# A change to a kernel

A Trainium2 kernel in Tile for eight cores. Each change is traced through the code before it is run; then its result is given, and at the end why.

## The inputs

From the reference program:

~~~python
D_MODEL = 1024
BATCH = 1
SEQ = 256
DEPTH = 2
GRID_W = 64
CTX_LEN = 256
ROPE_THETA = 10000.0
NORM_EPS = 1e-6
LB_FLOOR = 1e-30
Q_BLOCK = 128
CHUNK = 64
DA_HEADS = 4
DA_QK_DIM = 64
DA_V_DIM = 2 * DA_QK_DIM
HG_HEADS = 4
HG_K_DIM = 64
HG_V_DIM = 64
GD_HEADS = 4
GD_K_DIM = 64
GD_V_DIM = 64
GD_CONV = 3
FFN_CONV = 3
D_FF = 2816
DA_QK_W = DA_HEADS * 2 * DA_QK_DIM
DA_V_W = DA_HEADS * DA_V_DIM
HG_K_W = HG_HEADS * HG_K_DIM
HG_V_W = HG_HEADS * HG_V_DIM
GD_K_W = GD_HEADS * GD_K_DIM
GD_V_W = GD_HEADS * GD_V_DIM
MIX_W = DA_V_W + HG_V_W + GD_V_W
IN_SPLIT = (DA_QK_W, DA_QK_W, DA_V_W, HG_K_W, HG_V_W, 2 * HG_K_W, HG_V_W,
            2 * GD_K_W + GD_V_W, 2 * GD_HEADS, 2 * GD_HEADS, GD_V_W)
IN_COLS = sum(IN_SPLIT)
F32 = jnp.float32
kernel_name = "hybrid_diffattn_hgrn2_gdn_convffn_dit"
_drawn_inputs = setup_float32
def setup_float32(seed: int = 0) -> dict:
    key = jax.random.key(0)
    ks = jax.random.split(key, 24)
    def nrm(k, shape, s):
        return jax.random.normal(k, shape, F32) * s
    dt = jnp.exp(jax.random.uniform(ks[15], (DEPTH, 2, GD_HEADS), F32, math.log(1e-3), math.log(1e-1)))
    return {
        'x': nrm(ks[0], (BATCH, SEQ, D_MODEL), 1.0),
        'c': nrm(ks[1], (BATCH, D_MODEL), 1.0),
        'ctx': nrm(ks[2], (BATCH, CTX_LEN, D_MODEL), 1.0),
        'c_ctx': nrm(ks[3], (D_MODEL,), 1.0),
        'ada_w': nrm(ks[4], (DEPTH, D_MODEL, 6 * D_MODEL), 0.5 * D_MODEL ** -0.5),
        'ada_b': nrm(ks[5], (DEPTH, 6 * D_MODEL), 0.01),
        'norm_g': 1.0 + nrm(ks[6], (DEPTH, 4, D_MODEL), 0.02),
        'w_in': nrm(ks[7], (DEPTH, D_MODEL, IN_COLS), D_MODEL ** -0.5),
        'w_out': nrm(ks[8], (DEPTH, MIX_W, D_MODEL), MIX_W ** -0.5),
        'da_lambda': nrm(ks[9], (DEPTH, 4, DA_QK_DIM), 0.1),
        'da_subln_g': 1.0 + nrm(ks[10], (DEPTH, DA_V_DIM), 0.02),
        'hg_lb_logits': nrm(ks[11], (DEPTH, 2, HG_K_W), 0.1),
        'hg_norm_g': 1.0 + nrm(ks[12], (DEPTH, HG_V_DIM), 0.02),
        'gd_conv_w': nrm(ks[13], (DEPTH, GD_CONV, 2 * GD_K_W + GD_V_W), GD_CONV ** -0.5),
        'gd_a_log': jnp.log(jax.random.uniform(ks[14], (DEPTH, 2, GD_HEADS), F32, 1.0, 16.0)),
        'gd_dt_bias': dt + jnp.log(-jnp.expm1(-dt)),
        'gd_norm_g': 1.0 + nrm(ks[16], (DEPTH, GD_V_DIM), 0.02),
        'ffn_w_up': nrm(ks[17], (DEPTH, D_MODEL, 2 * D_FF), D_MODEL ** -0.5),
        'ffn_conv_w': nrm(ks[18], (DEPTH, FFN_CONV, 2 * D_FF), FFN_CONV ** -0.5),
        'ffn_conv_b': nrm(ks[19], (DEPTH, 2 * D_FF), 0.01),
        'ffn_w_down': nrm(ks[20], (DEPTH, D_FF, D_MODEL), D_FF ** -0.5),
    }
def setup_float32(seed=0):
    import zlib
    import numpy as np
    out = dict(_drawn_inputs(seed))
    spreads = {}
    factors = {'norm_g': 2.873,
     'da_lambda': 4.228,
     'da_subln_g': 8.0,
     'hg_lb_logits': 8.0,
     'hg_norm_g': 8.0,
     'gd_norm_g': 8.0,
     'ffn_conv_b': 8.0}
    for name, (base, spread) in spreads.items():
        noise = np.random.default_rng([zlib.crc32(name.encode()), seed]).standard_normal(out[name].shape)
        drawn = base * np.exp(spread * noise) if base else spread * noise
        out[name] = jnp.asarray(drawn.astype(out[name].dtype))
    for name, factor in factors.items():
        out[name] = (out[name] * factor).astype(out[name].dtype)
    return out
def setup_inputs():
    return {k: jnp.asarray(v).astype(jnp.bfloat16) for k, v in setup_float32(0).items()}
~~~

## The kernel

This version passes the check below. Parts that the changes do not touch are left out, as marked.

~~~python
import math
from contextlib import ExitStack
import numpy as np
import ml_dtypes
import concourse.bass as bass
from concourse import mybir
BF = mybir.dt.bfloat16
F32 = mybir.dt.float32
U8 = mybir.dt.uint8
AF = mybir.ActivationFunctionType
OP = mybir.AluOpType
AX = mybir.AxisListType
G8 = [list(range(8))]
EPS = 1e-6
LEV = [1, 2, 4, 8, 16, 32, 64]
FT = [(0, 128), (128, 128), (256, 96)]
def input_shard_spec():
    ax = ("core_a", "core_b", "hbm")
    return {
        "ada_w": (None, None, ax),
        "ada_b": (None, ax),
        "ffn_w_down": (None, ax, None),
    }
def _tables():
# ... lines 25 to 27 left out
    PM = np.zeros((2, 128, 2, 256), np.float32)
    PN = np.zeros((2, 128, 2, 256), np.float32)
    PL = np.zeros((2, 128, 2, 256), np.float32)
# ... lines 31 to 67 left out
    for R in range(8):
# ... lines 69 to 88 left out
def kernel(tc, ins, outs):
    nc = tc.nc
    V, A, PE, PO, SP = nc.vector, nc.scalar, nc.tensor, nc.gpsimd, nc.sync
# ... lines 92 to 101 left out
    ):
        region = ExitStack()
        region.enter_context(tc.manual_schedule(engines={mybir.EngineType.SP, mybir.EngineType.Pool}))
        ET = mybir.EngineType
        MIX_ENG = {ET.SP}
        cnt = [0]
        def nm(s):
            cnt[0] += 1
            return f"{s}_{cnt[0]}"
        NB = {"A": 2, "X": 2, "H": 2, "D": 1, "G": 1}
        cyc = [0]
        def stream(st):
            if st is None:
                cyc[0] += 1
                st = "AXHDAXHG"[cyc[0] % 8]
            return st
        def ps(st=None):
            st = stream(st)
            return pp.tile([128, 512], F32, name=nm("ps"), tag="ps" + st, bufs=NB[st])
        def psb(st=None):
            st = stream(st)
            return pp.tile([128, 1024], BF, name=nm("psb"), tag="ps" + st, bufs=NB[st])
        def T(shape, dt=BF, name="t", pool=None, tag=None):
            return (pool or ap).tile(shape, dt, name=nm(name), tag=tag or name)
        def mm(out, lhsT, rhs, start=True, stop=True):
            return PE.matmul(out, lhsT, rhs, start=start, stop=stop)
        cond = cp.tile([16, 128], BF, name="cond")
        SP.dma_start(out=cond[0:8, :], in_=ins["c"][0].rearrange("(k p) -> k p", p=128))
        SP.dma_start(out=cond[8:16, :], in_=ins["c_ctx"][:].rearrange("(k p) -> k p", p=128))
        xo = ap.tile([128, 512], BF, name="xo_in", tag="send")
# ... lines 132 to 138 left out
        tb = cp.tile([128, 2048], BF, name="tb")
        A.dma_start(out=tb[:, 1536:1792], in_=tabs["tb"][0, :, 1536:1792])
        ident = tb[:, 1536:1664]
        adaw = []
        def load_ada(l):
            w = wp.tile([128, 8, 768], BF, name=f"adaw{l}", tag="adaw")
            for hf in range(2):
                SP.dma_start(
                    out=w[:, hf * 4:hf * 4 + 4, :],
                    in_=ins["ada_w"][l].rearrange("(k p) n -> p k n", p=128)[:, hf * 4:hf * 4 + 4, :])
            adaw.append(w)
        load_ada(0)
        adab = cp.tile([12, 128], BF, name="adab")
        SP.dma_start(out=adab[:], in_=ins["ada_b"][:, :].rearrange("l (j p) -> (l j) p", p=128))
        ngr = cp.tile([64, 128], BF, name="ngr")
        SP.dma_start(out=ngr[:], in_=ins["norm_g"][:, :, :].rearrange("l m (k p) -> (l m k) p", p=128))
        W = [dict() for _ in range(2)]
        def gated(tile_el, src_el):
            V.tensor_copy(tile_el, src_el)
        def load_in(l):
            wi = ins["w_in"][l].rearrange("(k p) n -> p k n", p=128)
            wa = wp.tile([128, 8, 128], BF, name=f"wa{l}", tag="wa")
            wr = wp.tile([128, 8, 128], BF, name=f"wr{l}", tag="wr")
            wg = wp.tile([128, 8, 192], BF, name=f"wg{l}", tag="wg")
            wb = wp.tile([128, 8, 322], BF, name=f"wb{l}", tag="wb")
            wab = wp.tile([128, 8, 16], BF, name=f"wab{l}", tag="wab")
# ... lines 165 to 172 left out
        def load_qk(l):
            wi = ins["w_in"][l].rearrange("(k p) n -> p k n", p=128)
            for j in range(2):
                SP.dma_start(out=W[l]["wa"][:, :, j * 64:j * 64 + 64], in_=wi[:, :, bass.ds(pid * 64 + 512 * j, 64)])
        def load_gate(l):
            wi = ins["w_in"][l].rearrange("(k p) n -> p k n", p=128)
            wgate = wp.tile([128, 8, 512], BF, name=f"wgate{l}", tag="wgate")
            SP.dma_start(out=wgate[:, :, 0:256], in_=wi[:, :, 2560:2816])
            SP.dma_start(out=wgate[:, :, 256:512], in_=wi[:, :, 3600:3856])
            W[l].update(wgate=wgate)
        def load_wo(l, dep=None):
            wo = wp.tile([128, 8, 1024], BF, name=f"wo{l}", tag="wo")
            if dep is not None:
                gated(wo[0:1, 0, 0:1], dep)
            SP.dma_start(out=wo[:, 0:4, :], in_=ins["w_out"][l, 0:512].rearrange("(k p) n -> p k n", p=128))
            for q in range(2):
                SP.dma_start(out=wo[q * 64:q * 64 + 64, 4:8, :], in_=ins["w_out"][l, 512 + q * 256:768 + q * 256].rearrange("(k p) n -> p k n", p=64))
            W[l].update(wo=wo)
        def load_ffn(l, dep=None):
            wu = wp.tile([128, 8, 704], BF, name=f"wu{l}", tag="wu")
            wd = wp.tile([128, 3, 1024], BF, name=f"wd{l}", tag="wd")
            if dep is not None:
                gated(wu[0:1, 0, 0:1], dep)
                gated(wd[0:1, 0, 0:1], dep)
            up = ins["ffn_w_up"][l].rearrange("(k p) n -> p k n", p=128)
            for j in range(2):
                SP.dma_start(out=wu[:, :, j * 352:j * 352 + 352], in_=up[:, :, bass.ds(pid * 352 + 2816 * j, 352)])
            for i, (o, n) in enumerate(FT):
                SP.dma_start(out=wd[0:n, i, :], in_=ins["ffn_w_down"][l, o:o + n, :])
            W[l].update(wu=wu, wd=wd)
        fcr = cp.tile([8, 2, 352], BF, name="fcr")
        gcr = cp.tile([6, 3, 64], BF, name="gcr")
        tf = cp.tile([128, 514], F32, name="tf")
        tu = cp.tile([128, 1344], U8, name="tu")
# ... lines 207 to 215 left out
        lpb = cp.tile([128, 2, 256], BF, name="lpb")
        lbl = cp.tile([128, 2, 64], BF, name="lbl")
        gdab = cp.tile([128, 2, 2], BF, name="gdab")
        hgd = cp.tile([128, 2, 128], BF, name="hgd")
        dan = cp.tile([64, 2, 128], BF, name="dan")
        D = SP.dma_start
# ... lines 222 to 247 left out
        mhalf = cp.tile([128, 16], F32, name="mhalf")
        PO.memset(mhalf[:], -0.5)
        epst = cp.tile([128, 1], F32, name="epst")
        V.memset(epst[:], EPS)
        def rsqrt(out, in_, n, scale):
            A.activation(in_, in_, AF.Ln, scale=scale, bias=epst[0:n])
            return A.activation(out, in_, AF.Exp, scale=-0.5)
        def use_set(name, after):
            with tc.issue_after(after.ins):
                return A.preload_act_table_set(name)
        LNEXP, SILU = "natural_log_exp_and_others", "silu_and_others"
        wz = cp.tile([128, 256], BF, name="wz")
        V.memset(wz[:], 0.0)
        def warm(n, width=256):
            p = ps()
            for _ in range(n):
                mm(p[:, 0:width], wz[:, 0:128], wz[:, 0:width])
# ... lines 265 to 271 left out
        condT = cp.tile([128, 2, 8], BF, name="condT")
        V.tensor_copy(condT[:].rearrange("p w k -> p (w k)"), p0[:, 0:16])
        adabT = cp.tile([128, 12], F32, name="adabT")
        V.tensor_copy(adabT[:], p0[:, 16:28])
        ngT = cp.tile([128, 2, 4, 8], F32, name="ngT")
        V.tensor_copy(ngT[:].rearrange("p l m k -> p (l m k)"), p0[:, 32:96])
        modT = {}
        GS, SHF, GB = {}, {}, {}
        def cond_steps(l):
            pt = ps("G")
            for j in range(6):
                for k in range(8):
                    mm(pt[:, j * 2:j * 2 + 2], adaw[l][:, k, j * 128:j * 128 + 128], condT[:, :, k], start=(k == 0), stop=(k == 7))
                yield
            mymod = cp.tile([128, 6, 2], F32, name=f"mymod{l}")
            V.tensor_tensor(mymod[:], pt[:, 0:12].rearrange("p (j w) -> p j w", w=2),
                            adabT[:, l * 6:l * 6 + 6].unsqueeze(2).to_broadcast([128, 6, 2]), OP.add)
            yield
            ev = cp.tile([128, 8, 12], F32, name=f"modT{l}")
            with tc.collective(replica_groups=G8, shared_outs=[ev[:]], sems=1) as cc:
                (recv,) = cc.sems
                inc = cc.remote_dma_broadcast_einops(ev[:], mymod[:].rearrange("p j w -> p (j w)"), remote_sem=recv, repeat="R p c -> S p R c")
                cc.wait_inc(recv, inc, acquire=[ev[:]])
            modT[l] = ev
        def mod_consts(l):
            for st in range(2):
                gs = cp.tile([128, 4, 2, 2], F32, name=f"gs{l}{st}")
                sh = cp.tile([128, 4, 2, 2], F32, name=f"sh{l}{st}")
                for g in range(2):
                    gq = slice(g * 4, g * 4 + 4)
                    V.scalar_tensor_tensor(gs[:, :, g, :], mod(l, 3 * st + 1)[:, gq, :], 1.0, ngT[:, l, 2 * st, gq].unsqueeze(2).to_broadcast([128, 4, 2]), OP.add, OP.mult)
                    V.tensor_copy(sh[:, :, g, :], mod(l, 3 * st)[:, gq, :])
                GS[l, st] = gs[:].rearrange("p q g w -> p (q g) w")
                SHF[l, st] = sh[:].rearrange("p q g w -> p (q g) w")
        def mod(l, m):
            return modT[l][:].rearrange("p r (j w) -> p (r j) w", w=2)[:, m * 8:m * 8 + 8, :]
        def gate_rows(l, st):
            nw = 2 - l
            n2 = 64 * nw
            g = T([128, 8, 2], F32, "gtmp", tp)
            V.tensor_tensor(g[:], mod(l, 3 * st + 2), ngT[:, l, 2 * st + 1, :].unsqueeze(2).to_broadcast([128, 8, 2]), OP.mult)
            gb = T([128, 4, 128], BF, "gbtmp", tp)
            for hf in range(2):
                PO.tensor_copy(gb[:, :, hf * nw * 32:(hf + 1) * nw * 32].rearrange("p q (w t) -> p q w t", w=nw),
                               g[:, hf * 4:hf * 4 + 4, 0:nw].unsqueeze(3).to_broadcast([128, 4, nw, 32]))
            yield
            pt = psb("G")
            for k in range(4):
                PE.transpose(pt[0:n2, k * 128:k * 128 + 128], gb[:, k, 0:n2], ident[:])
            yield
            r = cp.tile([n2, 512], BF, name=f"gate{l}{st}")
            A.copy(r[:], pt[0:n2, 0:512])
            GB[l, st] = r
            yield
        xr = ap.tile([128, 512], F32, name="xr")
        V.tensor_copy(xr[:], xo[:])
        pair = {}
        for n in (64, 32):
            pr = cp.tile([2 * n, 2, n], F32, name=f"pair{n}")
            for g in range(2):
                V.tensor_tensor(pr[:, g, :], ident[0:2 * n, 0:n], ident[0:2 * n, n:2 * n], OP.add)
            pair[n] = pr
        def row_rsqrt(ss, n, first=False):
            n2 = 2 * n
            p = ps("D")
            mm(p[0:n2, 0:1], pair[n][:].rearrange("p g t -> p (g t)"), ss)
            rs = T([128, 1], F32, "rs", tp)
            tot = T([128, 1], F32, "tot", tp)
            if first:
                V.tensor_scalar(tot[0:n2], p[0:n2, 0:1], 1.0 / 1024, EPS, OP.mult, OP.add)
                return rs, PO.tensor_tensor(rs[0:n2], tot[0:n2], mhalf[0:n2, 0:1], OP.pow)
            A.activation(tot[0:n2], p[0:n2, 0:1], AF.Ln, scale=1.0 / 1024, bias=epst[0:n2])
            return rs, A.activation(rs[0:n2], tot[0:n2], AF.Exp, scale=-0.5)
        def norm_part(x, n, first=False):
            n2 = 2 * n
            ss = T([128, 1], F32, "ss", tp)
            junk = T([128, 512], BF, "junk", tag="KE")
            A.activation(junk[0:n2], x[0:n2], AF.Square, accum_out=ss[0:n2])
            rs, last = row_rsqrt(ss[0:n2], n, first)
            if not first:
                use_set(SILU, last)
            xn = T([128, 512], BF, "xn", tag="QE")
            V.tensor_scalar(xn[0:n2], x[0:n2], rs[0:n2], None, OP.mult)
            pt = psb("D")
            for k in range(4):
                PE.transpose(pt[:, k * n2:k * n2 + n2], xn[0:n2, k * 128:k * 128 + 128], ident[0:n2, 0:n2])
            return pt
        def mod_gather(l, st, n, name, pt, tag):
            ho = T([128, 8, 64], BF, name + "o", tp)
            nw = n // 32
            tmp = T([128, 512], F32, "modtmp", tag="lab")
            bw = lambda a: a[:, :, 0:nw].unsqueeze(3).to_broadcast([128, 8, nw, 32])
            kw = lambda a: a.rearrange("p (k w t) -> p k w t", k=8, w=nw)
            V.tensor_tensor(kw(tmp[:, 0:8 * n]), kw(pt[:, 0:8 * n]), bw(GS[l, st]), OP.mult)
            hov = ho[:].rearrange("p k t -> p (k t)")[:, 0:8 * n]
            V.tensor_tensor(kw(hov), kw(tmp[:, 0:8 * n]), bw(SHF[l, st]), OP.add)
            hov = hov.rearrange("p (k t) -> p k t", k=8)
            hT = T([128, 2, 8, 8, 32], BF, name, tag=tag)
            with tc.collective(replica_groups=G8, shared_outs=[hT[:]], sems=nw) as cc:
                for w_ in range(nw):
                    inc = cc.remote_dma_broadcast_einops(hT[:, w_], hov[:, :, w_ * 32:w_ * 32 + 32], remote_sem=cc.sems[w_], repeat="R p k t -> S p k R t")
                for w_ in range(nw):
                    cc.wait_inc(cc.sems[w_], inc, acquire=[hT[:, w_]])
            return hov, hT
        def conv3(pv, w, n, ncol, out, bias=None):
            if bias is None:
                A.activation(out, pv, AF.Copy, scale=w(1))
            else:
                A.activation(out, pv, AF.Identity, scale=w(1), bias=bias)
            s = ncol // 256
            o3 = out.rearrange("p (s t) -> p s t", s=s)
            p3 = pv.rearrange("p (s t) -> p s t", s=s)
            V.scalar_tensor_tensor(o3[:, :, 1:256], p3[:, :, 0:255], w(0), o3[:, :, 1:256], OP.mult, OP.add)
            V.scalar_tensor_tensor(o3[:, :, 0:255], p3[:, :, 1:256], w(2), o3[:, :, 0:255], OP.mult, OP.add)
        xn0 = norm_part(xr, 64, True)
        for _ in cond_steps(0):
            pass
        mod_consts(0)
        hown0, hTt0 = mod_gather(0, 0, 64, "hT", xn0, "bigA")
        load_more(hown0[0:1, 0, 0:1])
        p1 = psb()
        PE.transpose(p1[:, 64:70], gcr[:].rearrange("r q e -> r (q e)")[:, 0:128], ident[0:6, 0:6])
        for b in range(2):
            PE.transpose(p1[b * 64:b * 64 + 64, 70:76], gcr[:, 2, :], ident[0:6, 0:6])
        gcw = cp.tile([128, 2, 6], F32, name="gcw")
        V.tensor_copy(gcw[:, 0, :], p1[:, 64:70])
        V.tensor_copy(gcw[:, 1, :], p1[:, 70:76])
        expA = cp.tile([128, 2], F32, name="expA")
        dtb = cp.tile([128, 2], F32, name="dtb")
        V.tensor_copy(dtb[:], gdab[:, :, 1])
        id4 = cp.tile([128, 4, 128], BF, name="id4")
        PO.tensor_copy(id4[:], ident.unsqueeze(1).to_broadcast([128, 4, 128]))
        region.close()
        region.enter_context(tc.manual_schedule(engines={mybir.EngineType.SP}))
        lc = {}
        def late_consts():
            sms, prs = [], []
            for l in range(2):
                pr = T([128, 2, 64], F32, "lampr", tp)
                v = lpb[:, l, :].rearrange("p (a b e) -> p a b e", a=2, b=2)
                V.tensor_tensor(pr[:], v[:, :, 0, :], v[:, :, 1, :], OP.mult)
                sm = T([128, 2], F32, "lamsm", tp)
                V.tensor_reduce(sm[:], pr[:], AX.X, OP.add)
                sms.append(sm)
            e01 = T([128, 2, 64], F32, "e01")
            mxl = T([128, 64], F32, "mxl")
            V.tensor_tensor(mxl[:], lbl[:, 0, :], lbl[:, 1, :], OP.max)
            for l in range(2):
                V.tensor_tensor(e01[:, l, :], lbl[:, l, :], mxl[:], OP.subtract)
            yield
            for l in range(2):
                A.activation(sms[l][:], sms[l][:], AF.Exp)
            A.activation(e01[:], e01[:], AF.Exp)
            p1 = psb("G")
            for i, (o, n) in enumerate(FT):
                for g in range(2):
                    PE.transpose(p1[0:n, (i * 2 + g) * 8:(i * 2 + g) * 8 + 8], fcr[:, g, o:o + n], ident[0:8, 0:8])
            yield
            coef = []
            for l in range(2):
                lam_init = 0.8 - 0.6 * math.exp(-0.3 * l)
                lam = T([128, 1], F32, "lam", tp)
                V.tensor_tensor(lam[:], sms[l][:, 0:1], sms[l][:, 1:2], OP.subtract)
                V.tensor_scalar(lam[:], lam[:], lam_init, None, OP.add)
                cf = cp.tile([128, 1], F32, name=f"coef{l}")
                V.scalar_tensor_tensor(cf[:], lam[:], dsel[:, 1:2], dsel[:, 0:1], OP.mult, OP.add)
                coef.append(cf)
            lc["coef"] = coef
            yield
            sme = T([128, 64], F32, "sme")
            V.tensor_tensor(sme[:], e01[:, 0, :], e01[:, 1, :], OP.add)
            V.reciprocal(sme[:], sme[:])
            lb1 = cp.tile([128, 64], F32, name="lb1")
            V.tensor_tensor(lb1[:], e01[:, 1, :], sme[:], OP.mult)
            lc["lb1m"] = cp.tile([128, 64], F32, name="lb1m")
            V.tensor_scalar(lc["lb1m"][:], lb1[:], -1.0, 1.0, OP.mult, OP.add)
            lc["lb1f"] = cp.tile([128, 64], F32, name="lb1f")
            V.tensor_scalar(lc["lb1f"][:], lb1[:], 1e-30, None, OP.max)
            yield
            fcw = cp.tile([128, 3, 2, 8], F32, name="fcw")
            V.memset(fcw[:], 0.0)
            for i, (o, n) in enumerate(FT):
                V.tensor_copy(fcw[0:n, i].rearrange("p g r -> p (g r)"), p1[0:n, i * 16:i * 16 + 16])
            lc["fcw"] = fcw
        for l in range(2):
            w = W[l]
            lam_init = 0.8 - 0.6 * math.exp(-0.3 * l)
            hown, hTt = (hown0, hTt0) if l == 0 else mod_gather(l, 0, 64, "hT", norm_part(xr, 64), "bigA")
            hP = hTt[:].rearrange("p w k r t -> p k w (r t)")
            hN = hTt[:].rearrange("p w k r (c i) -> p k w c r i", c=2)
            KM = [(k % 2) * 4 + k // 2 for k in range(8)]
            if l == 1:
                load_ffn(1, hTt[0:1, 0, 0, 0, 0:1])
            with (tc.issue_after(svi.ins) if l else ExitStack()):
                for j in range(4):
                    PO.tensor_copy(w["wr"][:, :, j * 32:j * 32 + 32], w["wa"][:, :, (j ^ 1) * 32:(j ^ 1) * 32 + 32])
                PO.tensor_copy(w["wb"][:, :, 320:322].unsqueeze(3), w["wab"][:].rearrange("p k (a x) -> p k a x", a=2)[:, :, :, bass.ds(d * 4 + h, 1)])
            pA, pR, pG1, pG2 = ps("D"), ps("G"), ps("H"), ps("H")
            nat = lambda t, n, m=512: t[0:n, 0:m].rearrange("p (c r i) -> p c r i", r=8, i=16)
# ... lines 471 to 514 left out
            V.tensor_tensor(kT[:, 0:256], t1[64:128], t2[64:128], OP.add)
            A.activation(qn_(1), pv_(pA[0:64, 256:512]), AF.Copy, scale=0.125)
            A.activation(kT[:, 256:512], pA[64:128, 256:512], AF.Copy)
            nown = 64 if l == 0 else 32
            n2 = 2 * nown
            send = T([128, 8, 128], BF, "send")
            chs = [0, 1, 2, 3] if l == 0 else [0, 1]
            nch = len(chs)
            blks = range(nch // 2)
            oo = T([128, 4, 128], BF, "oo")
            gate = T([128, 4, 128], F32, "gate")
            vh = lambda c: xt[:, c, 192:256]
            r3 = lambda t: t.rearrange("p (c t) -> p c t", c=2)
            gb_ = lambda t, c: t[(c // 2) * 64:(c // 2) * 64 + 64, (c % 2) * 128:(c % 2) * 128 + 128]
            cs = lambda t, c, n=128: t[:, c * n:c * n + n]
            bc = lambda a: a.unsqueeze(2).to_broadcast([128, 4, 64])
            def hg_steps():
                lf = T([128, 4, 64], F32, "lf")
# ... lines 533 to 535 left out
                KS = float(2.0 ** 40)
# ... lines 537 to 565 left out
                def flip(srcs, mat):
                    p = ps("H")
                    for b in range(2):
                        jobs = [(src, j) for src in srcs for j in range(2)]
                        for n_, (src, j) in enumerate(jobs):
                            mm(p[b * 64:b * 64 + 64, 0:256], src[:, b * 2 + j, :], mat[:, j, :], start=(n_ == 0), stop=(n_ == len(jobs) - 1))
                    return p
# ... lines 573 to 580 left out
                E = T([128, 9, 256], F32, "E")
                hb2 = r3(hb[:])
                def e_ops(lo, hi):
                    for li in range(lo, hi):
                        B = LEV[li]
                        v = lambda t: t.rearrange("p (n u x) -> p n u x", u=2, x=B)
                        bv, ev = v(hb[:]), v(E[:, li, :])
                        ref = bv[:, :, 0, B - 1:B].to_broadcast([128, 128 // B, B])
                        V.tensor_tensor(ev[:, :, 0, :], ref, bv[:, :, 0, :], OP.subtract)
                        PO.tensor_tensor(ev[:, :, 1, :], bv[:, :, 1, :], ref, OP.subtract)
                Eb = T([128, 9, 256], BF, "Eb")
                QE = T([128, 8, 256], BF, "QE")
                KE = T([128, 8, 256], BF, "KE")
                bl = lambda a, n: a[:].unsqueeze(1).to_broadcast([128, n, 256])
                el = T([128, 2], F32, "el")
                HS = T([128, 4, 128], BF, "HS")
# ... lines 597 to 617 left out
                def ke_ops(lo, hi):
                    V.tensor_tensor(KE[:, lo:hi, :], Eb[:, lo:hi, :], bl(hk, hi - lo), OP.mult)
                    h7 = min(hi, 7)
                    V.tensor_tensor(QE[:, lo:h7, :], Eb[:, lo:h7, :], bl(hq, h7 - lo), OP.mult)
                def level(li):
                    B = LEV[li]
                    lp_ = []
                    for b in blks:
                        p = ps("H")
                        for c in (2 * b, 2 * b + 1):
                            qv = gb_(QE[:, li, :], c).rearrange("p (n u x) -> p n u x", u=2, x=B)[:, :, 1, :]
                            mm(p[:, (c % 2) * 64:(c % 2) * 64 + 64].rearrange("p (n x) -> p n x", x=B), gb_(KE[:, li, :], c), qv)
                        lp_.append(p)
                    return lp_
                def place(li, lp_):
                    B = LEV[li]
                    for b in blks:
                        V.copy_predicated(HS[:, 2 * b:2 * b + 2, :].rearrange("p c (n u x) -> p c n u x", u=2, x=B)[:, :, :, 1, :],
                                          mh[:, li, :].rearrange("p (n x) -> p n x", x=B).unsqueeze(1).to_broadcast([128, 2, 64 // B, B]),
                                          lp_[b][:, 0:128].rearrange("p (c n x) -> p c n x", c=2, x=B))
# ... lines 638 to 692 left out
            def da_steps():
                for qt in range(nch):
                    lo = 0 if qt < 2 else 256
                    nk = 512 - lo
                    pS = ps("D")
                    mm(pS[:, 0:nk], qT[:, qt * 128:qt * 128 + 128], kT[:, lo:512])
                    yield
                    ng = T([128, 1], F32, "ng", tp)
                    V.tensor_reduce(ng[:], pS[:, 0:nk], AX.X, OP.max, negate=True)
                    yield
                    P = T([128, 512], BF, "P", tp)
                    sm = T([128, 1], F32, "sm", tp)
                    A.activation(P[:, 0:nk], pS[:, 0:nk], AF.Exp, bias=ng[:], accum_out=sm[:])
                    yield
                    ptp = psb("D")
                    for c in range(nk // 128):
                        PE.transpose(ptp[:, c * 128:c * 128 + 128], P[:, c * 128:c * 128 + 128], ident[:])
                    V.reciprocal(sm[:], sm[:])
                    V.tensor_tensor(sm[:], sm[:], lc["coef"][l][:], OP.mult)
                    yield
                    PT = T([128, 512], BF, "PT", tp)
                    V.tensor_copy(PT[:, 0:nk], ptp[:, 0:nk])
                    yield
                    pO = ps("D")
                    for c in range(nk // 128):
                        mm(pO[:, 0:128], PT[:, c * 128:c * 128 + 128], vda[:, lo // 128 + c, :], start=(c == 0), stop=(c == nk // 128 - 1))
                    yield
                    A.activation(send[:, qt, :], pO[:, 0:128], AF.Copy, scale=sm[:])
                    yield
            def gate_steps():
                pg = ps("G")
                for k in range(8):
                    mm(pg[nown:n2, :], hown[:, k, 0:nown], w["wgate"][:, KM[k], :], start=(k == 0), stop=(k == 7))
                    if k % 4 == 3:
                        yield
                gt_ = gate[nown:n2]
                sgv = lambda t: t[nown:n2]
                gx, gt1, gt2 = T([128, 512], F32, "gx", tag="cv"), T([128, 512], F32, "gt1", tag="dec"), T([128, 512], F32, "gt2", tag="sq")
                A.copy(sgv(gx), pg[nown:n2, :])
                yield
                A.activation(sgv(gt1), sgv(gx), AF.Abs)
                yield
                A.activation(sgv(gt1), sgv(gt1), AF.Exp, scale=-1.0)
                yield
                A.activation(sgv(gt1), sgv(gt1), AF.Ln, bias=1.0)
                PO.tensor_scalar(sgv(gt2), sgv(gx), 0.0, None, OP.min)
                yield
                PO.tensor_tensor(sgv(gt2), sgv(gt2), sgv(gt1), OP.subtract)
                yield
                yield
                A.activation(sgv(gt2), sgv(gt2), AF.Exp)
                yield
                gv4 = lambda t: t[nown:n2].rearrange("p (a h e) -> p a h e", a=2, h=4)
                for a in range(2):
                    PO.tensor_tensor(gt_[:, :, a * 64:a * 64 + 64], gv4(gt2)[:, a], gv4(gx)[:, a], OP.mult)
                PO.tensor_tensor(gt_, gt_, hgd[nown:n2, l, :].unsqueeze(1).to_broadcast([nown, 4, 128]), OP.mult)
                PO.tensor_scalar(gate[0:nown], dan[0:nown, l, :].unsqueeze(1).to_broadcast([nown, 4, 128]), 1.0 - lam_init, None, OP.mult)
                yield
            def const_steps():
                if l == 0:
                    yield from late_consts()
                    yield
                yield from gate_steps()
                yield from gate_rows(l, 0)
                yield from gate_rows(l, 1)
                if l == 0:
                    yield from cond_steps(1)
            fillers = {"h": hg_steps(), "d": da_steps(), "c": const_steps()}
            def fill(which):
                for f in which:
                    next(fillers[f], None)
            use_set(LNEXP, last_silu)
            mix = ExitStack()
            mix.enter_context(tc.manual_schedule(engines=MIX_ENG))
            pt = psb("A")
            pt2 = psb("A")
# ... lines 769 to 793 left out
            pgr, pgc = ps("X"), ps("X")
# ... lines 795 to 824 left out
            def gflip(i):
                p = ps("A")
                for b in range(2):
                    for j in range(2):
                        mm(p[b * 64:b * 64 + 64, 0:256], xf[:, b * 2 + j, i * 64:i * 64 + 64], pm[:, j, :], start=(j == 0), stop=(j == 1))
                return p
# ... lines 831 to 841 left out
            NAT, X, U, XU, SCT = [], [], [], [], T([128, 4, 128], BF, "SCT")
            pn_ = []
            for b in range(2):
                p = ps("A" if b else "X")
# ... lines 846 to 865 left out
            def tflip(b):
                p = ps("A")
                for c in range(2):
                    for j in range(2):
                        mm(p[:, c * 256:c * 256 + 256], pm[:, j, c * 128:c * 128 + 128], xf[:, b * 2 + j, 64:320], start=(j == 0), stop=(j == 1))
                (A.copy if b == 1 else V.tensor_copy)(xt[:, b * 2:b * 2 + 2, :].rearrange("p c e -> p (c e)"), p[:])
            def scores(b):
                p = ps("A")
                for c in range(2):
                    mm(cs(p, c), gb_(gk, b * 2 + c), gb_(gq, b * 2 + c))
                return p
            R = T([128, 4, 128], BF, "R")
# ... lines 878 to 882 left out
                    py = ps("A")
# ... lines 884 to 887 left out
                    px.append(ps("X"))
# ... lines 889 to 927 left out
                p = ps("A")
# ... lines 929 to 932 left out
            GT = {}
            pz2 = ps("X")
# ... lines 935 to 939 left out
                p = ps("A")
# ... lines 941 to 946 left out
            p = ps("X")
# ... lines 948 to 951 left out
            pw = ps("A")
# ... lines 953 to 960 left out
            p = ps("X")
# ... lines 962 to 964 left out
            SG = {3: S3[64:128, :], 0: S0[:], 1: S1[:]}
            fill("hd")
            for b in reversed(blks):
                p = ps("A")
# ... lines 969 to 982 left out
            V.tensor_copy(send[:, nch:2 * nch, :], p[:, 0:nch * 128].rearrange("p (c e) -> p c e", c=nch))
            mix.close()
            if l == 0:
                mod_consts(1)
            rx = T([128, 8, 128], BF, "rx", tag="Eb")
            with tc.collective(replica_groups=G8, shared_outs=[rx[:]], sems=1) as cc:
                (recv,) = cc.sems
                inc = cc.remote_dma_broadcast_einops(rx[0:n2], send[:, 0:2 * nch, :], remote_sem=recv, rearrange="R (S i) q f -> S (q i) R f")
                cc.wait_inc(recv, inc, acquire=[rx[:]])
            sd = T([128, 4, 128], F32, "sd", tag="QE")
            rv = rx[0:n2].rearrange("p (h d) f -> p h d f", d=2)
            V.tensor_tensor(sd[0:n2], rv[:, :, 0, :], rv[:, :, 1, :], OP.add)
            sqo = T([128, 4, 128], F32, "sqo", tag="KE")
            A.activation(sqo[0:n2], sd[0:n2], AF.Square)
            so = T([128, 4, 2], F32, "so")
            V.tensor_reduce(so[0:n2], sqo[0:n2].rearrange("p h (s e) -> p h s e", s=2), AX.X, OP.add)
            sv_ = T([128, 4, 2], F32, "sv_")
            svi = PO.tensor_copy(sv_[nown:n2], so[nown:n2])
            V.tensor_tensor(sv_[0:nown], so[0:nown, :, 0:1].to_broadcast([nown, 4, 2]), so[0:nown, :, 1:2].to_broadcast([nown, 4, 2]), OP.add)
            V.tensor_scalar(sv_[0:nown], sv_[0:nown], 0.5, None, OP.mult)
            ro = T([128, 4, 2], F32, "ro")
            rsqrt(ro[0:n2], sv_[0:n2], n2, 1.0 / 64)
            rb = lambda t: t.rearrange("p h (s e) -> p (h s) e", s=2)
            V.tensor_tensor(rb(sd[0:n2]), rb(sd[0:n2]), ro[0:n2].rearrange("p h s -> p (h s)").unsqueeze(2).to_broadcast([n2, 8, 64]), OP.mult)
            mixn = T([128, 4, 128], BF, "mixn", tag="sgm")
            V.tensor_tensor(mixn[0:n2], sd[0:n2], gate[0:n2], OP.mult)
            pt = psb("D")
            for k in range(4):
                PE.transpose(pt[:, k * n2:k * n2 + n2], mixn[0:n2, k, :], ident[0:n2, 0:n2])
            mT = T([128, 512], BF, "mT")
            V.tensor_copy(mT[:, 0:4 * n2], pt[:, 0:4 * n2])
            if l == 1:
                xr1 = T([64, 512], F32, "xr1")
                for g in range(2):
                    PO.tensor_copy(xr1[g * 32:g * 32 + 32], xr[g * 64:g * 64 + 32])
                xc = xr1
            else:
                xc = xr
            def add_normed(pm2, st):
                ss = T([128, 1], F32, "s2_", tp)
                junk = T([128, 512], BF, "junk", tag="KE")
                A.activation(junk[0:n2], pm2[0:n2, :], AF.Square, accum_out=ss[0:n2])
                rr, _ = row_rsqrt(ss[0:n2], nown)
                tmp = T([128, 512], F32, "xtmp", tag="E")
                V.scalar_tensor_tensor(tmp[0:n2], pm2[0:n2, :], rr[0:n2], GB[l, st][0:n2, :], OP.mult, OP.mult)
                V.tensor_tensor(xc[0:n2], xc[0:n2], tmp[0:n2], OP.add)
            pmx = ps("A")
            for hf in range(2):
                for k in range(8):
                    mm(pmx[hf * nown:hf * nown + nown, :], mT[:, k * nown:k * nown + nown], w["wo"][:, (k % 2) * 4 + k // 2, hf * 512:hf * 512 + 512], start=(k == 0), stop=(k == 7))
            add_normed(pmx, 0)
            fown, fTt = mod_gather(l, 1, nown, "fT", norm_part(xc, nown), "bigB")
            nt = nch * 128
            if l == 0:
                load_wo(1, fTt[0:1, 0, 0, 0, 0:1])
            fN = fTt[:].rearrange("p w k r (c i) -> p k w c r i", c=2)
            acts = []
            acts = []
# ... lines 1041 to 1066 left out
            with tc.collective(replica_groups=G8, shared_outs=[rf[:]], sems=2) as cc:
                for q in range(2):
                    inc = cc.remote_dma_broadcast_einops(rf[:, q * npc:q * npc + npc, :], ff[:, q * npc:q * npc + npc, :], remote_sem=cc.sems[q], rearrange="R (S i) c f -> S (R i) c f")
                for q in range(2):
                    cc.wait_inc(cc.sems[q], inc, acquire=[rf[:, q * npc:q * npc + npc, :]])
            pf = ps("A")
            for hf in range(2):
                for c in range(nch):
                    mm(pf[hf * nown:hf * nown + nown, :], sel[:, c, 0:nown], rf[:, c, hf * 512:hf * 512 + 512], start=(c == 0), stop=(c == nch - 1))
            with tc.issue_after(use_set(LNEXP, last_silu).ins):
                add_normed(pf, 1)
        xb = T([64, 512], BF, "xb")
        V.tensor_copy(xb[:], xr1[:])
        xa = T([64, 8, 512], BF, "xa", tag="bigA")
        with tc.collective(replica_groups=G8, shared_outs=[xa[:]], sems=1) as cc:
            (recv,) = cc.sems
            inc = cc.remote_dma_broadcast_einops(xa[:], xb[:], remote_sem=recv, repeat="R p c -> S p R c")
            cc.wait_inc(recv, inc, acquire=[xa[:]])
        for g in range(2):
            for c in range(2):
                (SP if c else A).dma_start(
                    out=outs[0][0, c * 128:c * 128 + 128, g * 512:g * 512 + 512].rearrange("(r i) f -> i r f", i=16),
                    in_=xa[g * 32 + c * 16:g * 32 + c * 16 + 16, :, :])
        region.close()
~~~

## The check

Each version is built for the chip and then run in the instruction-level simulator with its race detector on. The run must end, and the outputs must be finite and agree with the reference within bounds. A version can fail by a data race, a semaphore race, a deadlock, NaN or inf, wrong values, a read of memory that it has not written, or a refusal by the build. The simulator fills memory that was never written with NaN and refuses most reads of bytes that still belong to an earlier tile. Tile gives a tile its slot at its first write; tiles of one tag take their slots in the order in which the code first writes them, while other ready work may be reordered; a deadlock over slots is found when the kernel is built.

## Change 1, to the kernel above

~~~diff
--- before.py
+++ after.py
@@ -294,34 +294,46 @@
                 cc.wait_inc(recv, inc, acquire=[ev[:]])
             modT[l] = ev
         def mod_consts(l):
-            for st in range(2):
-                gs = cp.tile([128, 4, 2, 2], F32, name=f"gs{l}{st}")
-                sh = cp.tile([128, 4, 2, 2], F32, name=f"sh{l}{st}")
-                for g in range(2):
-                    gq = slice(g * 4, g * 4 + 4)
-                    V.scalar_tensor_tensor(gs[:, :, g, :], mod(l, 3 * st + 1)[:, gq, :], 1.0, ngT[:, l, 2 * st, gq].unsqueeze(2).to_broadcast([128, 4, 2]), OP.add, OP.mult)
-                    V.tensor_copy(sh[:, :, g, :], mod(l, 3 * st)[:, gq, :])
-                GS[l, st] = gs[:].rearrange("p q g w -> p (q g) w")
-                SHF[l, st] = sh[:].rearrange("p q g w -> p (q g) w")
+            gs = cp.tile([128, 4, 2, 2], F32, name=f"gs{l}")
+            sh = cp.tile([128, 4, 2, 2], F32, name=f"sh{l}")
+            for g in range(2):
+                gq = slice(g * 4, g * 4 + 4)
+                V.scalar_tensor_tensor(gs[:, :, g, :], mod(l, 1)[:, gq, :], 1.0, ngT[:, l, 0, gq].unsqueeze(2).to_broadcast([128, 4, 2]), OP.add, OP.mult)
+                V.tensor_copy(sh[:, :, g, :], mod(l, 0)[:, gq, :])
+            GS[l, 0] = gs[:].rearrange("p q g w -> p (q g) w")
+            SHF[l, 0] = sh[:].rearrange("p q g w -> p (q g) w")
         def mod(l, m):
             return modT[l][:].rearrange("p r (j w) -> p (r j) w", w=2)[:, m * 8:m * 8 + 8, :]
-        def gate_rows(l, st):
-            nw = 2 - l
-            n2 = 64 * nw
-            g = T([128, 8, 2], F32, "gtmp", tp)
-            V.tensor_tensor(g[:], mod(l, 3 * st + 2), ngT[:, l, 2 * st + 1, :].unsqueeze(2).to_broadcast([128, 8, 2]), OP.mult)
-            gb = T([128, 4, 128], BF, "gbtmp", tp)
-            for hf in range(2):
-                PO.tensor_copy(gb[:, :, hf * nw * 32:(hf + 1) * nw * 32].rearrange("p q (w t) -> p q w t", w=nw),
-                               g[:, hf * 4:hf * 4 + 4, 0:nw].unsqueeze(3).to_broadcast([128, 4, nw, 32]))
+        CT, ROW = {}, {}
+        def mod_cols(l):
+            ct = T([128, 6, 4, 2, 2], BF, "modc")
+            t1 = T([128, 4, 2, 2], F32, "modc1", tp)
+            mg = lambda m: mod(l, m).rearrange("p (g q) w -> p q g w", g=2)
+            ngv = lambda m: ngT[:, l, m, :].rearrange("p (g q) -> p q g", g=2).unsqueeze(3).to_broadcast([128, 4, 2, 2])
+            for st in range(2):
+                V.tensor_tensor(ct[:, st], mg(3 * st + 2), ngv(2 * st + 1), OP.mult)
+                V.tensor_scalar(t1[:], mg(3 * st + 1), 1.0, None, OP.add)
+                V.tensor_tensor(ct[:, 2 + st], t1[:], ngv(2 * st), OP.mult)
+                V.tensor_copy(ct[:, 4 + st], mg(3 * st))
             yield
             pt = psb("G")
+            PE.transpose(pt[0:96, 0:128], ct[:].rearrange("p a q g w -> p (a q g w)"), ident[:])
+            yield
+            c = cp.tile([96, 128], BF, name=f"CT{l}")
+            A.copy(c[:], pt[0:96, 0:128])
+            CT[l] = c
+            yield
+        def mod_row(l, tab, nw):
+            n2 = 64 * nw
+            p = ps("G")
             for k in range(4):
-                PE.transpose(pt[0:n2, k * 128:k * 128 + 128], gb[:, k, 0:n2], ident[:])
+                o = tab * 16 + k * 4
+                pick = ident[0:96, o:o + 4].rearrange("p (g w) -> p g w", w=2)[:, :, 0:nw]
+                mm(p[0:n2, k * 128:k * 128 + 128], pick.unsqueeze(3).to_broadcast([96, 2, nw, 32]), CT[l][:])
             yield
-            r = cp.tile([n2, 512], BF, name=f"gate{l}{st}")
-            A.copy(r[:], pt[0:n2, 0:512])
-            GB[l, st] = r
+            r = cp.tile([n2, 512], BF, name=f"row{l}{tab}")
+            A.copy(r[:], p[0:n2, :])
+            ROW[l, tab] = r
             yield
         xr = ap.tile([128, 512], F32, name="xr")
         V.tensor_copy(xr[:], xo[:])
@@ -365,6 +377,40 @@
             V.tensor_tensor(kw(tmp[:, 0:8 * n]), kw(pt[:, 0:8 * n]), bw(GS[l, st]), OP.mult)
             hov = ho[:].rearrange("p k t -> p (k t)")[:, 0:8 * n]
             V.tensor_tensor(kw(hov), kw(tmp[:, 0:8 * n]), bw(SHF[l, st]), OP.add)
+            hov = hov.rearrange("p (k t) -> p k t", k=8)
+            hT = T([128, 2, 8, 8, 32], BF, name, tag=tag)
+            with tc.collective(replica_groups=G8, shared_outs=[hT[:]], sems=nw) as cc:
+                for w_ in range(nw):
+                    inc = cc.remote_dma_broadcast_einops(hT[:, w_], hov[:, :, w_ * 32:w_ * 32 + 32], remote_sem=cc.sems[w_], repeat="R p k t -> S p k R t")
+                for w_ in range(nw):
+                    cc.wait_inc(cc.sems[w_], inc, acquire=[hT[:, w_]])
+            return hov, hT
+        def norm_mod_gather(l, st, x, n, name, tag):
+            n2, nw = 2 * n, n // 32
+            ss = T([128, 1], F32, "ss", tp)
+            junk = T([128, 512], BF, "junk", tag="KE")
+            xg = T([128, 512], BF, "xg", tag="QE")
+            A.activation(junk[0:n2], x[0:n2], AF.Square, accum_out=ss[0:n2])
+            V.tensor_tensor(xg[0:n2], x[0:n2], ROW[l, 2 + st][0:n2], OP.mult)
+            o = (4 + st) * 16
+            pt = ps("X")
+            kw = lambda a: a.rearrange("p (k w t) -> p k w t", k=8, w=nw)
+            pick = ident[0:96, o:o + 16].rearrange("p (k w) -> p k w", w=2)[:, :, 0:nw]
+            mm(kw(pt[:, 0:8 * n]), CT[l][:], pick.unsqueeze(3).to_broadcast([96, 8, nw, 32]), start=True, stop=False)
+            rs, last = row_rsqrt(ss[0:n2], n)
+            dg = T([128, 128], BF, "dgn", tp)
+            V.tensor_scalar(dg[0:n2, 0:n2], ident[0:n2, 0:n2], rs[0:n2], None, OP.mult)
+            for k in range(4):
+                mm(pt[:, k * n2:k * n2 + n2], xg[0:n2, k * 128:k * 128 + 128], dg[0:n2, 0:n2], start=False, stop=(k == 3))
+            ho = T([128, 8, 64], BF, name + "o", tp)
+            hov = ho[:].rearrange("p k t -> p (k t)")[:, 0:8 * n]
+            if nw == 2:
+                last = A.copy(kw(hov)[:, :, 0], kw(pt[:, 0:8 * n])[:, :, 0])
+                V.tensor_copy(kw(hov)[:, :, 1], kw(pt[:, 0:8 * n])[:, :, 1])
+            else:
+                last = A.copy(hov[:, 0:4 * n], pt[:, 0:4 * n])
+                V.tensor_copy(hov[:, 4 * n:8 * n], pt[:, 4 * n:8 * n])
+            use_set(SILU, last)
             hov = hov.rearrange("p (k t) -> p k t", k=8)
             hT = T([128, 2, 8, 8, 32], BF, name, tag=tag)
             with tc.collective(replica_groups=G8, shared_outs=[hT[:]], sems=nw) as cc:
@@ -456,7 +502,7 @@
         for l in range(2):
             w = W[l]
             lam_init = 0.8 - 0.6 * math.exp(-0.3 * l)
-            hown, hTt = (hown0, hTt0) if l == 0 else mod_gather(l, 0, 64, "hT", norm_part(xr, 64), "bigA")
+            hown, hTt = (hown0, hTt0) if l == 0 else norm_mod_gather(l, 0, xr, 64, "hT", "bigA")
             hP = hTt[:].rearrange("p w k r t -> p k w (r t)")
             hN = hTt[:].rearrange("p w k r (c i) -> p k w c r i", c=2)
             KM = [(k % 2) * 4 + k // 2 for k in range(8)]
@@ -522,7 +568,7 @@
             nch = len(chs)
             blks = range(nch // 2)
             oo = T([128, 4, 128], BF, "oo")
-            gate = T([128, 4, 128], F32, "gate")
+            gate = T([128, 4, 128], BF, "gate")
             vh = lambda c: xt[:, c, 192:256]
             r3 = lambda t: t.rearrange("p (c t) -> p c t", c=2)
             gb_ = lambda t, c: t[(c // 2) * 64:(c // 2) * 64 + 64, (c % 2) * 128:(c % 2) * 128 + 128]
@@ -753,8 +799,12 @@
                     yield from late_consts()
                     yield
                 yield from gate_steps()
-                yield from gate_rows(l, 0)
-                yield from gate_rows(l, 1)
+                if l == 0:
+                    yield from mod_cols(0)
+                nw = 2 - l
+                yield from mod_row(l, 0, nw)
+                yield from mod_row(l, 3, nw)
+                yield from mod_row(l, 1, nw)
                 if l == 0:
                     yield from cond_steps(1)
             fillers = {"h": hg_steps(), "d": da_steps(), "c": const_steps()}
@@ -983,34 +1033,37 @@
             V.tensor_copy(send[:, nch:2 * nch, :], p[:, 0:nch * 128].rearrange("p (c e) -> p c e", c=nch))
             mix.close()
             if l == 0:
-                mod_consts(1)
+                cols1 = mod_cols(1)
+                next(cols1)
             rx = T([128, 8, 128], BF, "rx", tag="Eb")
             with tc.collective(replica_groups=G8, shared_outs=[rx[:]], sems=1) as cc:
                 (recv,) = cc.sems
                 inc = cc.remote_dma_broadcast_einops(rx[0:n2], send[:, 0:2 * nch, :], remote_sem=recv, rearrange="R (S i) q f -> S (q i) R f")
                 cc.wait_inc(recv, inc, acquire=[rx[:]])
-            sd = T([128, 4, 128], F32, "sd", tag="QE")
+            sd = T([128, 4, 128], BF, "sd", tag="QE")
             rv = rx[0:n2].rearrange("p (h d) f -> p h d f", d=2)
             V.tensor_tensor(sd[0:n2], rv[:, :, 0, :], rv[:, :, 1, :], OP.add)
             sqo = T([128, 4, 128], F32, "sqo", tag="KE")
             A.activation(sqo[0:n2], sd[0:n2], AF.Square)
+            sdg = T([128, 4, 128], BF, "sdg", tag="E")
+            svi = V.tensor_tensor(sdg[0:n2], sd[0:n2], gate[0:n2], OP.mult)
             so = T([128, 4, 2], F32, "so")
             V.tensor_reduce(so[0:n2], sqo[0:n2].rearrange("p h (s e) -> p h s e", s=2), AX.X, OP.add)
             sv_ = T([128, 4, 2], F32, "sv_")
-            svi = PO.tensor_copy(sv_[nown:n2], so[nown:n2])
             V.tensor_tensor(sv_[0:nown], so[0:nown, :, 0:1].to_broadcast([nown, 4, 2]), so[0:nown, :, 1:2].to_broadcast([nown, 4, 2]), OP.add)
-            V.tensor_scalar(sv_[0:nown], sv_[0:nown], 0.5, None, OP.mult)
             ro = T([128, 4, 2], F32, "ro")
-            rsqrt(ro[0:n2], sv_[0:n2], n2, 1.0 / 64)
-            rb = lambda t: t.rearrange("p h (s e) -> p (h s) e", s=2)
-            V.tensor_tensor(rb(sd[0:n2]), rb(sd[0:n2]), ro[0:n2].rearrange("p h s -> p (h s)").unsqueeze(2).to_broadcast([n2, 8, 64]), OP.mult)
+            A.activation(sv_[nown:n2], so[nown:n2], AF.Ln, scale=1.0 / 64, bias=epst[nown:n2])
+            A.activation(sv_[0:nown], sv_[0:nown], AF.Ln, scale=1.0 / 128, bias=epst[0:nown])
+            A.activation(ro[0:n2], sv_[0:n2], AF.Exp, scale=-0.5)
             mixn = T([128, 4, 128], BF, "mixn", tag="sgm")
-            V.tensor_tensor(mixn[0:n2], sd[0:n2], gate[0:n2], OP.mult)
+            rb = lambda t, q: t[0:n2, q * 2:q * 2 + 2].rearrange("p h (s e) -> p (h s) e", s=2)
             pt = psb("D")
-            for k in range(4):
-                PE.transpose(pt[:, k * n2:k * n2 + n2], mixn[0:n2, k, :], ident[0:n2, 0:n2])
             mT = T([128, 512], BF, "mT")
-            V.tensor_copy(mT[:, 0:4 * n2], pt[:, 0:4 * n2])
+            for q in range(2):
+                V.tensor_tensor(rb(mixn, q), rb(sdg, q), ro[0:n2, q * 2:q * 2 + 2].rearrange("p h s -> p (h s)").unsqueeze(2).to_broadcast([n2, 4, 64]), OP.mult)
+                for k in (2 * q, 2 * q + 1):
+                    PE.transpose(pt[:, k * n2:k * n2 + n2], mixn[0:n2, k, :], ident[0:n2, 0:n2])
+                (V.tensor_copy if q else A.copy)(mT[:, q * 2 * n2:(q + 1) * 2 * n2], pt[:, q * 2 * n2:(q + 1) * 2 * n2])
             if l == 1:
                 xr1 = T([64, 512], F32, "xr1")
                 for g in range(2):
@@ -1018,22 +1071,26 @@
                 xc = xr1
             else:
                 xc = xr
-            def add_normed(pm2, st):
+            def add_normed(pm2, st, out=None):
                 ss = T([128, 1], F32, "s2_", tp)
                 junk = T([128, 512], BF, "junk", tag="KE")
                 A.activation(junk[0:n2], pm2[0:n2, :], AF.Square, accum_out=ss[0:n2])
+                tmp = T([128, 512], F32, "xtmp", tag="E")
+                V.tensor_tensor(tmp[0:n2], pm2[0:n2, :], ROW[l, st][0:n2, :], OP.mult)
                 rr, _ = row_rsqrt(ss[0:n2], nown)
-                tmp = T([128, 512], F32, "xtmp", tag="E")
-                V.scalar_tensor_tensor(tmp[0:n2], pm2[0:n2, :], rr[0:n2], GB[l, st][0:n2, :], OP.mult, OP.mult)
-                V.tensor_tensor(xc[0:n2], xc[0:n2], tmp[0:n2], OP.add)
+                V.scalar_tensor_tensor((xc if out is None else out)[0:n2], tmp[0:n2], rr[0:n2], xc[0:n2], OP.mult, OP.add)
             pmx = ps("A")
             for hf in range(2):
                 for k in range(8):
                     mm(pmx[hf * nown:hf * nown + nown, :], mT[:, k * nown:k * nown + nown], w["wo"][:, (k % 2) * 4 + k // 2, hf * 512:hf * 512 + 512], start=(k == 0), stop=(k == 7))
             add_normed(pmx, 0)
-            fown, fTt = mod_gather(l, 1, nown, "fT", norm_part(xc, nown), "bigB")
+            fown, fTt = norm_mod_gather(l, 1, xc, nown, "fT", "bigB")
             nt = nch * 128
             if l == 0:
+                for _ in cols1:
+                    pass
+                for _ in mod_row(1, 2, 2):
+                    pass
                 load_wo(1, fTt[0:1, 0, 0, 0, 0:1])
             fN = fTt[:].rearrange("p w k r (c i) -> p k w c r i", c=2)
             acts = []
@@ -1073,10 +1130,9 @@
             for hf in range(2):
                 for c in range(nch):
                     mm(pf[hf * nown:hf * nown + nown, :], sel[:, c, 0:nown], rf[:, c, hf * 512:hf * 512 + 512], start=(c == 0), stop=(c == nch - 1))
+            xb = T([64, 512], BF, "xb") if l else None
             with tc.issue_after(use_set(LNEXP, last_silu).ins):
-                add_normed(pf, 1)
-        xb = T([64, 512], BF, "xb")
-        V.tensor_copy(xb[:], xr1[:])
+                add_normed(pf, 1, xb)
         xa = T([64, 8, 512], BF, "xa", tag="bigA")
         with tc.collective(replica_groups=G8, shared_outs=[xa[:]], sems=1) as cc:
             (recv,) = cc.sems
~~~

### Trace

1. Hunks in order.
   - `mod_consts` keeps only the st=0 pair (tiles `gs{l}`, `sh{l}`).
   - `gate_rows` goes. `mod_cols` is new: `ct` tag "modc", `t1`, a "G" bank, `CT{l}` [96,128]. `mod_row` is new: a "G" bank, `row{l}{tab}`.
   - `norm_mod_gather` is new: tags "KE" and "QE", an "X" bank, "dgn", and the same collective.
   - Layer 1 and the FFN norm call it.
   - `gate` becomes bf16.
   - `const_steps` runs `mod_cols(0)` and three rows.
   - `mod_consts(1)` becomes `next(cols1)`.
   - `sd` becomes bf16, `sdg` (tag "E") is added, `svi` moves to VectorE, and `sv_[nown:n2]` is filled by ScalarE.
   - mixn and mT are split into two halves.
   - `add_normed` is reordered and gains `out`.
   - `xb` is allocated inside the loop.

2. GS and SHF keys. Only `(l,0)` is written now. The remaining `mod_gather` call is `mod_gather(0, 0, 64, ...)`, which reads `GS[0,0]` after `mod_consts(0)`. Nothing printed reads `GS[0,1]`, `GS[1,*]` or `GB`.

3. CT row order. `mg` maps chunk k = g*4+q to [q,g,w], and `ct` is [6,4,2,2], so the transpose has 96 rows indexed a*16+q*4+g*2+w. Table a holds gates at 0 and 1, scales at 2 and 3, shifts at 4 and 5. The patterns have three free dimensions, which fits a two-tensor VectorE op. The transpose writes bf16 to `pt[0:96, 0:128]` from a [128,96] input, with unit step and an even count, so every word is whole.

4. `mod_row` indices. For tab=3, k=0 gives o=48, k=2 gives o=56 and k=3 gives o=60, covering q=0..3. The one-hot picks expand to (g,w,t), n2 = 2*nw*32 columns. The result is n2 rows by 128 features at column k*128. Output row g*64+w*32+t matches `xr` for nw=2, and g*32+t matches `xr1` for nw=1. Each matmul opens its own columns with start=True and nothing accumulates, so clearing bits of the same bank is harmless. Is a stationary operand with step 0 legal? The Trainium skill describes operands as start address plus step/count pairs, and three free dimensions fit; its weight-load column-step range includes 0. No printed rule refuses it, though builder behaviour on a repeated stationary column is not visible.

5. Who writes each ROW before its read?
   - Layer 0: `add_normed(pmx,0)` reads ROW[0,0], the FFN norm ROW[0,3], `add_normed(pf,1)` ROW[0,1]. All three come from `const_steps`.
   - Layer 1: the entry norm reads ROW[1,2] with 128 rows, from `mod_row(1, 2, 2)`. Then ROW[1,0], ROW[1,3] and ROW[1,1], 64 rows each, come from layer 1's fillers with nw=1.
   - CT[1] is finished by `for _ in cols1` before `mod_row(1, 2, 2)`.

6. Does `const_steps` run to its end? The old layer-0 tail had 3+3 yields for the gate rows; the new one has 3+2+2+2 = 9, so three more `next` calls are needed before `cond_steps(1)` sets `modT[1]`, which `next(cols1)` reads. Layer 1 has 6 against 6. The fill calls are largely left out; whether a drain loop exists is not printed, so this is not decided here. The two layers already differ widely in yield count, which suits a drain but does not prove one.

7. Accumulation in `norm_mod_gather`. The first matmul, start=True, writes all 128 partitions and 8n columns: 512 for n=64, 256 for n=32. Columns run (k w t) with k=q*2+g. For q=0 the next matmul, start=False, writes columns 0..n2-1; q=2 starts at 2*n2, q=3 ends at 4*n2 = 8n. Token order within n2 is g*n+w*32+t, so its column is (2q+g)*n+w*32+t, the same order. The bits of these 8n columns in the bank's quadrants were all set by the first matmul, hence the four add. Only the last has stop=True; the skill's PSUM page states that `last_mm` has no observable effect. `row_rsqrt` uses a "D" bank between, so no other first_mm enters the "X" bank. The sum is shift + rs*x*scale, as before.

8. Legality of the operands: CT and `ident[0:96]` start at partition 0, K=96; `xg` and `dg` are bf16. The scalar `rs` is [n2,1] fp32. The split copies read one bank from ScalarE and VectorE. Could they collide? Tile orders two engines on one bank, so they run one after the other. The same covers mT, where `A.copy` of half 0 follows half-0 transposes while PE writes half 1 of the same bank.

9. `use_set(SILU, last)`, with `last` now `A.copy`. That copy reads `pt`, whose last matmul needs `dg`, which needs the Exp of `row_rsqrt`. So the preload cannot overtake the Ln and Exp. Copy is in every set.

10. Slots. "QE": the mixing tile, `sd`, `xg`; `sd` is last read by sqo and sdg, both earlier than pmx. "KE": the mixing tile, sqo, then the junk tiles. "E": `sdg` is last read by the q=1 mixn product; `xtmp` follows, and its source pmx needs mT, which needs mixn. No tile waits on a later one of its own tag. "G" has one bank; late_consts, gate_steps, mod_cols, mod_row and cond_steps run one after another inside one generator, each evacuated before the next first write. `cols1` first writes its "G" bank only when resumed after the FFN norm.

11. `svi`. Formerly a Pool op held layer 1's Pool copies through `issue_after`. That context adds an edge only from instructions on the named instruction's engine, so with a VectorE `svi` the two PO copies get none. Do they lose data safety? They read `wa` and `wab` and write `wr`, `wb`; Tile derives those dependencies itself, so only placement is loosened. Pool is outside the manual set by then, which lists SP only.

12. Norm arithmetic. The removed Pool copy wrote `sv_[nown:n2]`; now `A.activation(sv_[nown:n2], so[nown:n2], AF.Ln, scale=1/64)` writes it, and `sv_[0:nown]` is updated with 1/128, equal to the former 0.5 times 1/64. Both halves are written before Exp reads `sv_[0:n2]`. Start partition 64 or 32 is on a quadrant.

13. `add_normed`: tmp = pm2*ROW, then tmp*rr+xc, algebraically equal to the old form, at most one PSUM input each. In layer 1 the last call writes `xb`[0:64] with n2=64; layer 0 passes None. The broadcast reads `xb` after that write, and nothing printed reads `xr1` after it.

14. Precision: `gate`, `sd`, `sdg`, the ROW tables and the diagonal of rs are rounded to bf16, each up to about 2^-8 relative. The residual stays fp32 until the output cast, and accumulations stay fp32 in PSUM or in `accum_out`. No reduction writes bf16.

15. Space: three more 1 KiB rows, two 256-byte CT tiles and a few small tiles, against `gate` shrinking by 1 KiB and gbtmp's two 1 KiB buffers leaving. Net growth is small and the total is not printed.

16. Weighing: no printed line reads unwritten bytes, leaves an access unordered or breaks an index. The riskiest new access is the add onto the shift in the "X" bank, closed by the full-width start=True matmul. Residual doubt lies in the unseen drain of `const_steps`, the step-0 stationary operand and the bf16 roundings. The forecast is that this version would pass.

Verdict before the run: it passes the check (chance of passing: 77 in 100).

### Result

The version was refused by the build.

~~~text
AssertionError: matmul: the stationary operand (lhsT) lowers to [[2048, 96], [1, 4], [0, 32]], which must be a [K, M] pattern with exactly one free dimension (got 3 dims including the partition dim); slice or rearrange lhsT so its free dims merge (the compiler back end: "RHS AP can only have one free dimension")
~~~

## Trying a fix

The message refuses a matmul's stationary operand because it keeps two free dimensions. Step 4 of the trace raised this operand but accepted it. In `mod_row`, `pick` is a slice of `ident`, a view of `tb` with 2048 columns, hence [2048, 96]. With `nw` = 2 the four adjacent columns `(g w)` merge to [1, 4], and the new `to_broadcast([96, 2, nw, 32])` adds [0, 32]. Steps 1 and 0 cannot merge. With `nw` = 1 the pattern would be [2, 2], [0, 32], refused too. The repair here supplies 64 * nw real columns with one step. One copy per call expands all sixteen table columns, so each k takes one contiguous slice of n2 columns. The broadcast in `norm_mod_gather` is a moving operand, and its stationary `CT[l][:]` has one free dimension, so it stays.

~~~diff
--- before.py
+++ after.py
@@ -326,9 +326,11 @@
         def mod_row(l, tab, nw):
             n2 = 64 * nw
+            pick = ident[0:96, tab * 16:tab * 16 + 16].rearrange("p (k w) -> p k w", w=2)[:, :, 0:nw]
+            pk = T([96, 512], BF, "pick", tp)
+            PO.tensor_copy(pk[:, 0:4 * n2].rearrange("p (k w t) -> p k w t", k=8, w=nw),
+                           pick.unsqueeze(3).to_broadcast([96, 8, nw, 32]))
             p = ps("G")
             for k in range(4):
-                o = tab * 16 + k * 4
-                pick = ident[0:96, o:o + 4].rearrange("p (g w) -> p g w", w=2)[:, :, 0:nw]
-                mm(p[0:n2, k * 128:k * 128 + 128], pick.unsqueeze(3).to_broadcast([96, 2, nw, 32]), CT[l][:])
+                mm(p[0:n2, k * 128:k * 128 + 128], pk[:, k * n2:k * n2 + n2], CT[l][:])
             yield
             r = cp.tile([n2, 512], BF, name=f"row{l}{tab}")
~~~

Each stationary operand is now [96, n2] with one free dimension of step 1. Its column order is g, w, t as before, and the copy writes exactly the 4 * n2 columns read. The new `pick` tile takes 1 KiB per buffer, the size of the removed `gbtmp`, and no yield is added. The remaining risks are the SBUF total, the unseen drain of `const_steps`, and the partial-column accumulation in `norm_mod_gather`, which this build error may have hidden. Chance of passing: 77 in 100.

The patched version passed the check.

The run confirms that the stationary operand was the fault and that the shift accumulation and the drain behind `modT[1]` pass; the patched version was not run on a chip. It removes the refused operand itself, at the price of one Pool copy per call; the `pick` tiles of all calls share the buffers of one tag. "expands all sixteen table columns" holds for `nw` = 2; with `nw` = 1 the copy takes eight.

## Why change 1 failed

The deciding rule comes from the message: a stationary operand has a partition dimension and exactly one free dimension. The Trainium skill's SBUF page describes operands in general as several step/count pairs, so this rule is stricter. Before the change `gate_rows` kept it: its `PO.tensor_copy` wrote the repetition into `gb` as real bytes, and each transpose took the plain slice `gb[:, k, 0:n2]`.

On a chip. The build refuses this version, so no program exists and nothing reaches a chip.

The trace in hindsight. Step 4 went wrong. It asked "Is a stationary operand with step 0 legal?" and answered "No printed rule refuses it", with a reservation about the builder. The "weight-load column-step range" on which it leaned is a condition for Fast Weight Load and speaks of a single step between columns; it does not admit two free dimensions. The step counted "three free dimensions" without merging them and asking how many were left. In the change's other matmuls the stationary operands, `CT[l][:]` and `xg[0:n2, k * 128:k * 128 + 128]`, have one free dimension each.

Step 16 listed this operand as residual doubt but ranked the add onto the shift in the "X" bank as the riskiest access. The patched version passed with that accumulation unchanged, as step 7 argued. It also settles the doubt of step 6: `const_steps` ran far enough to set `modT[1]` before `next(cols1)` read it. Step 11 miscounts: its "two PO copies" are two statements but five instructions, four from the `j` loop and one into `wb`; its conclusion does not depend on the number.

To carry over. When a change passes a broadcast or sliced view as `lhsT`, merge its free dims by hand: outside the DoubleRow perf modes the builder accepts one only, and a repeat with step 0 does not merge with another free dim of more than one element. One way out is to store the repetition as bytes first, as the repair does.
